# A change to a kernel

A Trainium2 kernel in raw Bass. Each change is traced through the code before it is run; then its result is given, and at the end why.

## The inputs

From the reference program:

~~~python
D_MODEL = 1024
BATCH = 1
SEQ = 256
DEPTH = 2
BRANCH_WIDTH = 512
N_BRANCHES = 3
SWA_Q_HEADS = 8
SWA_KV_HEADS = 2
SWA_GROUP = SWA_Q_HEADS // SWA_KV_HEADS
SWA_HEAD_DIM = BRANCH_WIDTH // SWA_Q_HEADS
WINDOW = 128
N_BUCKETS = 32
MAX_DISTANCE = 128
CONV_CHANNELS = BRANCH_WIDTH
CONV_WIDTH = 31
MLA_HEADS = 8
MLA_Q_RANK = 256
MLA_KV_RANK = 128
MLA_NOPE_DIM = 64
MLA_ROPE_DIM = 32
MLA_V_DIM = BRANCH_WIDTH // MLA_HEADS
ROPE_THETA = 10000.0
Q_BLOCK = 128
D_FF = 4 * D_MODEL
EPS = 1e-6
NEG_INF = -1e30
IN_SPLIT_SIZES = (
    SWA_Q_HEADS * SWA_HEAD_DIM,
    SWA_KV_HEADS * SWA_HEAD_DIM,
    SWA_KV_HEADS * SWA_HEAD_DIM,
    2 * CONV_CHANNELS,
    MLA_Q_RANK,
    MLA_KV_RANK,
    MLA_ROPE_DIM,
    N_BRANCHES * D_MODEL,
)
IN_COLS = sum(IN_SPLIT_SIZES)
IN_SPLIT_POINTS = tuple(sum(IN_SPLIT_SIZES[: i + 1]) for i in range(len(IN_SPLIT_SIZES) - 1))
GRID_W = 64
CTX_LEN = 256
RET_HEADS = 4
RET_DK = 128
RET_DV = 128
RET_CHUNK = 128
NA_HEADS = 8
def setup_inputs(seed=0):
    out = dict(first_inputs(seed))
    for name, value in second_inputs(seed + 1).items():
        if name != "x":
            out[name + "_2"] = value
    return out
def setup_inputs(seed=0):
    import zlib
    import numpy as np
    out = dict(_drawn_inputs(seed))
    spreads = {}
    factors = {'swa_sinks': 7.705,
     'g_q_norm': 8.0,
     'g_kv_norm': 4.817,
     'b_dw': 2.871,
     'b_conv_ln': 5.753,
     'ctx_2': 3.421,
     'b_mod_2': 5.042,
     'ab_log_decay_2': 28.64,
     'ab_rpb_2': 64.0,
     'pool_scale_2': 5.812,
     'moe_b_r1_2': 40.706,
     'moe_b_r2_2': 46.406}
    for name, (base, spread) in spreads.items():
        noise = np.random.default_rng([zlib.crc32(name.encode()), seed]).standard_normal(out[name].shape)
        drawn = base * np.exp(spread * noise) if base else spread * noise
        out[name] = jnp.asarray(drawn.astype(out[name].dtype))
    for name, factor in factors.items():
        out[name] = (out[name] * factor).astype(out[name].dtype)
    return out
~~~

## The kernel

This version passes the check below. Parts that the changes do not touch are left out, as marked.

~~~python
from contextlib import ExitStack
import numpy as np
import concourse.bass as bass
from concourse import mybir
F32 = mybir.dt.float32
F32R = mybir.dt.float32r
I32 = mybir.dt.int32
ALU = mybir.AluOpType
ACT = mybir.ActivationFunctionType
AX = mybir.AxisListType
P = 128
T = 256
# ... lines 13 to 26 left out
EXPERTS, GROUPS, PER_GROUP = 32, 4, 8
RET = 4
GRID = 64
POOL_SIZES = (2, 4, 8, 16)
CW = 4096
RING = 4
# ... lines 33 to 35 left out
GATE_UNITS = {u: 12 + i for i, u in enumerate((0, 1, 2, 3, 4, 6, 8, 10, 12, 14))}
MOD_UNITS = {u: i for i, u in enumerate((1, 3, 5, 7, 9, 11, 13, 15, 16, 17))}
# ... lines 38 to 46 left out
PLACE = {what: n for n, what in enumerate(layer_order())}
LAYER_CHUNKS = len(PLACE)
C_AB = LAYERS * LAYER_CHUNKS
C_ABOUT = C_AB + AB_CHUNKS
C_POOL = C_ABOUT + 2
N_CHUNKS = C_POOL + 1
EXPERT_CHUNKS = 3
GROUP_OF = 4
# ... lines 55 to 60 stand in the diff
    return chunk_of(layer, "in", pair // 2)
def chunk_mlp(layer):
    return chunk_of(layer, "mlp")
BRANCH_ORDER = (0, 2, 1)
def columns(spec):
    at, out = 0, {}
    for name, n in spec:
        out[name] = (at, at + n)
        at += n
    return out, at
# ... lines 71 to 76 left out
CONST, N_CONST = columns([
    ("ident", P), ("ones", P), ("mask_cur", P), ("mask_prev", P), ("lower", P),
    ("swap64", P), ("before", P), ("slot_no", SLOTS), ("full", MAX_ROUNDS), ("na_mask", GRID), ("rope_freq", 1), ("rope_sign", 1), ("sum4", 2), ("left_f", 2), ("left_b", 2),
# ... lines 80 to 89 left out
def shape_constants():
# ... lines 91 to 100 left out
    put("before", p[:, None] < p[None, :])
    put("slot_no", np.arange(SLOTS)[None, :])
    put("full", SLOTS * np.arange(MAX_ROUNDS)[None, :])
# ... lines 104 to 130 left out
    cos, sin = np.cos(ang).T, np.sin(ang).T
    put2("axial_cos", np.concatenate([cos, cos]))
    put2("axial_sin", np.concatenate([-sin, sin]))
    counts = np.zeros((P, 4, T), np.float32)
    for g, w in enumerate(POOL_SIZES):
# ... lines 136 to 141 stand in the diff
        self.sems, self.count, self.at = {}, {}, {}
        self.engine, self.owner = None, {}
    def sem(self, kind):
        if kind not in self.sems:
            self.sems[kind] = self.stack.enter_context(self.nc.semaphore(kind))
        return self.sems[kind]
    def give(self, ins, kind, *key):
        assert self.owner.setdefault(kind, self.engine) == self.engine, f"{kind}: one engine raises a semaphore"
        self.count[kind] = self.count.get(kind, 0) + 1
        if key:
            self.at[(kind, *key)] = (kind, self.count[kind])
        ins.then_inc(self.sem(kind), 1)
        return self.count[kind]
    def note(self, event, kind, value):
        self.at[event] = (kind, value)
    def of(self, *event):
        if self.counted:
            return self.counted[event]
        return self.at.get(event, ("not_counted_yet", 1))
    def wait(self, eng, *event):
        kind, value = self.of(*event)
        eng.wait_ge(self.sem(kind), value)
    def base(self, kind, value=None):
# ... lines 165 to 167 left out
def two_blocks_kernel(nc, stream, experts, tokens, ctx_tokens, params, consts, consts2, pool_counts, positions,
                      na_bias, out, counted):
    stack = ExitStack()
    with stack:
        def sb(name, shape, dt=F32):
            return stack.enter_context(nc.sbuf_tensor(name, shape, dt))
        S = Signals(nc, stack, counted)
        shared = {"ring": [P, RING, CW], "h": [P, KT, T], "scratch": [P, KT, T], "arena": [P, 14464], "smax": [P, 6, 512]}
        with ExitStack() as first_names:
            whole = {n: first_names.enter_context(nc.sbuf_tensor(n, v, F32)) for n, v in shared.items()}
        split = {n: sb(f"{n}_split", v, F32R) for n, v in shared.items()}
        ring = whole["ring"]
        x = sb("x", [P, KT, T])
        h = whole["h"]
        scratch = whole["scratch"]
        wide = sb("wide", [P, 8192])
        arena = whole["arena"]
        smax = whole["smax"]
        stat = sb("stat", [P, 2, 512])
        small = sb("small", [P, 384])
# ... lines 188 to 190 left out
        banks = [stack.enter_context(nc.psum_tensor(f"bank{i}", [P, 512], F32)) for i in range(4)]
# ... lines 192 to 195 left out
        def cst(name, i=0, n=None):
            a, b = CONST[name]
            return con[:, a + i:(b if n is None else a + i + n)]
        ident, ones = cst("ident"), cst("ones")
        def carve(tensor, spec):
            at, views = 0, {}
            for name, *dims in spec:
                n = int(np.prod(dims))
                v = tensor[:, at:at + n]
                if len(dims) > 1:
                    v = v.rearrange("p (a b) -> p a b", a=dims[0])
                views[name] = v
                at += n
            return views
        A = carve(arena, [("qa", 4, T), ("ka", T), ("va", 2, P), ("cq", 2, T), ("ckv", T), ("qn", 4, T),
# ... lines 211 to 214 left out
        HI = carve(split["arena"], [("up", 2, CW // 2), ("down", 2, CW // 2)])
        B = carve(arena, [("rq", 4, T), ("rk", 4, T), ("rv", 2, 512), ("nq", 4, T), ("nk", 4, T),
                          ("nv", 2, 512), ("rg", 4, T), ("rkc", 2, 512), ("rvc", 2, 512), ("nkc", 4, T),
                          ("nvc", 2, 512), ("yn", 4, T), ("con2", N_CONST2)])
        PL = carve(arena, [("pad", 1, T + 16), ("lvl", 2, T + 16), ("z", KT, T), ("counts", 4, T)])
        gates = wide[:, 0:24 * T].rearrange("p (a b) -> p a b", a=24)
# ... lines 221 to 227 stand in the diff
        rounds_i = sb("rounds", [P, 2], I32)
        hid = smax
        def flat2(v):
            return v.rearrange("p a b -> p (a b)")
        def rounds_of(eng, i):
            S.wait(eng, "rounds", i)
            return eng.value_load(rounds_i[0:1, 0:1], min_val=1, max_val=MAX_ROUNDS)
# ... lines 235 to 242 left out
        def bank_of(*fill):
            kind_bank = S.of("bank", *fill)
            return banks[kind_bank[1] % 4]
        def open_bank(pe, *fill):
            b = fills["n"] % 4
            last = fills["free"][b]
            if last is not None:
                S.wait(pe, "read", *last)
# ... lines 251 to 253 left out
            return banks[b]
# ... lines 255 to 262 left out
        def _(sp):
            S.engine = "sync"
            def load_chunk(n, frees=None):
                if n >= RING:
                    S.wait(sp, "chunk_used", n - RING)
                if n == C_POOL:
# ... lines 269 to 286 stand in the diff
                more = sp.value_load(rounds_i[0:1, 1:2], min_val=0, max_val=MAX_ROUNDS - 1)
                with sp.If(more > 0):
                    with sp.Fori(0, more) as rnd:
                        with sp.Fori(0, TURNS) as g:
                            turn(rnd * TURNS + g + TURNS, g)
            sp.dma_start(con[:, :], consts).then_inc(S.sem("consts_landed"), 16)
            sp.dma_start(x[:, :, :], tokens).then_inc(S.sem("tokens_landed"), 16)
            sp.dma_start(par[:, :], params).then_inc(S.sem("params_landed"), 16)
            n = 0
            while n < N_CHUNKS:
                mlp = [l for l in range(LAYERS) if n == chunk_mlp(l) + RING]
                if n == C_POOL:
                    load_experts(0)
                if mlp:
                    kind, done = S.of("mlp_done_base", mlp[0])
                    with sp.Fori(0, MLP_CHUNKS // 4 - 1) as i:
                        for j in range(4):
                            sp.wait_ge(S.sem("mlp_chunk_done"), i * 4 + (done + j + 1))
                            src = stream[bass.ds(i * 4 + (n + j), 1), :, :].rearrange("a p c -> p (a c)")
                            sp.dma_start(ring[:, (n + j) % RING, :], src)\
                              .then_inc(S.sem(f"slot_landed{(n + j) % RING}"), 16)
                    n += MLP_CHUNKS - RING
# ... lines 309 to 312 left out
            S.wait(sp, "x_normed", "post", 1, 1)
            sp.dma_start(out, x[:, :, :]).then_inc(S.sem("stored"), 16)
            sp.wait_ge(S.sem("stored"), 16)
        @block.gpsimd
        def _(pool):
            S.engine = "gpsimd"
            pool.dma_start(pos_i[:, :], positions).then_inc(S.sem("positions_landed"), 16)
# ... lines 320 to 327 stand in the diff
            S.wait(pool, "x_normed", "final")
            pool.dma_start(scratch[:, :, :], ctx_tokens).then_inc(S.sem("ctx_landed"), 16)
            S.wait(pool, "x_normed", "post", 0, 0)
            pool.dma_start(PL["counts"], pool_counts.rearrange("p (a b) -> p a b", a=4))\
# ... lines 332 to 334 left out
        def _(pe):
            S.engine = "tensor"
            def chunk(n):
                pe.wait_ge(S.sem(f"slot_landed{n % RING}"), 16 * (n // RING + 1))
                return ring[:, n % RING, :]
            def used_with(n, kind, value):
                S.note(("chunk_used", n), kind, value)
            def product(dst, terms, first=True):
                for i, (a, b) in enumerate(terms):
                    mm = pe.matmul(dst, a, b, start=(first and i == 0), stop=(i == len(terms) - 1))
                return mm
            def over_features(src, tiles, *fill, halves=1, squares_of=None):
                bank = open_bank(pe, *fill)
                if squares_of:
                    for k in range(0, tiles[0], 2):
                        S.wait(pe, "squares", *squares_of, k // 2)
                        for q in range(k, k + 2):
                            mm = pe.matmul(bank[:, 0:T], ones, src(0, q), start=(q == 0), stop=(q == tiles[0] - 1))
                    filled(mm, *fill)
                    return
                for j in range(halves):
                    mm = product(bank[:, j * T:(j + 1) * T], [(ones, src(j, k)) for k in range(tiles[j])])
                filled(mm, *fill)
            def rms_sum(tag):
                over_features(lambda j, k: scratch[:, k, :], [KT], "sum", *tag, squares_of=tag)
            def transposed(dst, src):
                return pe.transpose(dst, src, ident)
            def column_pair(src, n, col, *fill):
                w = chunk(n).rearrange("p (k c) -> p k c", k=KT)
                bank = open_bank(pe, *fill)
                for j in range(2):
                    c = (col + j) * P
                    mm = product(bank[:, j * T:(j + 1) * T], [(w[:, k, c:c + P], src[:, k, :]) for k in range(KT)])
                filled(mm, *fill)
            pe.wait_ge(S.sem("consts_landed"), 16)
            def in_pair(l, pair):
# ... lines 371 to 373 left out
                for j in range(2):
                    c = ((pair % 2) * 2 + j) * P
                    if pair == 2 and j == 1:
                        for t in range(2):
                            mm = product(bank[:, T + t * P:T + (t + 1) * P],
                                         [(h[:, k, t * P:(t + 1) * P], w[:, k, c:c + P]) for k in range(KT)])
                    elif not (pair == 4 and j == 1):
                        mm = product(bank[:, j * T:(j + 1) * T], [(w[:, k, c:c + P], h[:, k, :]) for k in range(KT)])
                filled(mm, "in", l, pair)
                used_with(n, *S.at[("filled", "in", l, pair)])
            def latent_up(l):
# ... lines 385 to 390 left out
                for i in range(2):
                    bank = open_bank(pe, "qn", l, i)
                    for j in range(2):
                        c = (2 * i + j) * P
                        mm = product(bank[:, j * T:(j + 1) * T], [(wq[:, k, c:c + P], cq[:, k, :]) for k in range(2)])
# ... lines 396 to 432 left out
            def turn(l, u):
                S.wait(pe, "probs", l, u)
                bank = open_bank(pe, "t", l, u)
                for i in range(3):
                    mm = transposed(bank[:, i * P:(i + 1) * P], smax[:, u % 4, i * P:(i + 1) * P])
                filled(mm, "t", l, u)
# ... lines 439 to 462 left out
            def to_model(src, chunk_at, wait_for, *fill):
# ... lines 464 to 488 left out
            def mlp(l):
# ... lines 490 to 511 left out
                def down(i, j):
                    slot = (n0 + j) % RING
                    pe.wait_ge(S.sem("mlp_low"), i * 8 + (lb + 2 * j + 2))
                    pe.wait_ge(S.sem("mlp_hidden"), i * 4 + (rb + j + 1))
                    lo = split["ring"][:, slot, 2048:4096].rearrange("p (f c) -> p f c", f=2)
                    hi = HI["down"][:, j % 2, :].rearrange("p (f c) -> p f c", f=2)
                    for f in range(2):
                        v = slice(f * T, (f + 1) * T)
                        for m in range(KT):
                            c = slice(m * P, (m + 1) * P)
                            mm = three(sums[m // 2][:, (m % 2) * T:(m % 2 + 1) * T], hi[:, f, c], lo[:, f, c],
                                       split["smax"][:, 2 + j % 2, v], split["smax"][:, 4 + j % 2, v], False, False)
                    mm.then_inc(S.sem("mlp_chunk_done"), 1)
# ... lines 525 to 658 left out
            for i in range(2):
                bank = open_bank(pe, "ret", i)
                for j in range(2):
# ... lines 662 to 666 left out
                    at = smax[:, 2 + hd, :]
# ... lines 668 to 671 left out
            for what, src in (("sum", lambda hd: B["rkc"].rearrange("p a (b t) -> p (a b) t", b=2)[:, hd, :]),
                              ("sum2", lambda hd: scratch[:, hd, :])):
                for i in range(2):
# ... lines 675 to 679 left out
                    for j in range(2):
                        mm = product(bank[:, j * T:(j + 1) * T], [(ones, src(2 * i + j))])
                    filled(mm, what, "head", i)
            def na_scores(u):
# ... lines 684 to 690 left out
                product(bank[:, 0:T], [(q, B["nk"][a:a + HD, hd // 2, :])])
                mm = product(bank[:, T:2 * T], [(q, B["nkc"][a:a + HD, hd // 2, :])])
# ... lines 693 to 699 left out
            def na_weigh(u):
# ... lines 701 to 704 left out
                mm = product(sums[u // 4][a:a + HD, t * P:(t + 1) * P],
# ... lines 706 to 718 left out
            to_model(lambda k: (B["rg"] if k < 4 else B["yn"])[:, k % 4, :], lambda half: C_ABOUT + half,
                     [("ret_ready", 0), ("y_ready", "na")], "ab_out")
            def layer_norm_sums(i, s):
                S.wait(pe, "added", i, s)
                over_features(lambda j, k: x[:, k, :], [KT], "sum", "post", i, s)
                over_features(lambda j, k: scratch[:, k, :], [KT], "sum2", "post", i, s, squares_of=("post", i, s))
            def moe(i):
                S.wait(pe, "h_ready", "mod", i, 1)
                bank = open_bank(pe, "router", i)
                for t in range(2):
                    mm = product(bank[:, t * 64:t * 64 + 36],
                                 [(h[:, k, t * P:(t + 1) * P], prm("w_router", (i * KT + k) * 36, 36)) for k in range(KT)])
                filled(mm, "router", i)
                for t in range(2):
                    for half in range(2):
                        bank = open_bank(pe, "rows", i, t, half)
                        for k in range(4):
                            mm = transposed(bank[:, k * P:(k + 1) * P], h[:, 4 * half + k, t * P:(t + 1) * P])
                        filled(mm, "rows", i, t, half)
                zero_sums("x_added", 1, "mlp") if i == 0 else zero_sums("added", 0, 1)
                S.wait(pe, "members", i)
                bank = open_bank(pe, "rank", i)
                product(bank[:, 0:32], [(cst("before"), member[:, 0, :])])
                product(bank[:, 32:64], [(ones, member[:, 0, :]), (cst("before"), member[:, 1, :])])
                filled(product(bank[:, 64:96], [(ones, member[:, 0, :]), (ones, member[:, 1, :])]), "rank", i)
                S.wait(pe, "rows_kept", i, 1, 1)
                banks_free()
                def raised(kind, it, add, per_turn):
                    pe.wait_ge(S.sem(f"moe{i}_{kind}"), it * per_turn + add)
# ... lines 748 to 765 stand in the diff
                        w = landed(it, 3 * e + c).rearrange("p (k c) -> p k c", k=4)
                        for kk in range(4):
# ... lines 768 to 810 stand in the diff
                fills["n"] = 0
                fills["free"] = [None] * 4
            layer_norm_sums(0, 0)
            moe(0)
            layer_norm_sums(0, 1)
            w = chunk(C_POOL)[:, 0:2048].rearrange("p (g k c) -> p g k c", g=4, k=2)
            for g in range(4):
                S.wait(pe, "pooled", g)
                bank = open_bank(pe, "pool", g)
                for j in range(2):
                    mm = product(bank[:, j * T:(j + 1) * T],
                                 [(w[:, g, k, j * P:(j + 1) * P], PL["z"][:, 2 * g + k, :]) for k in range(2)])
                filled(mm, "pool", g)
            used_with(C_POOL, *S.at[("filled", "pool", 3)])
            layer_norm_sums(1, 0)
            moe(1)
            layer_norm_sums(1, 1)
        @block.scalar
        def _(act):
# ... lines 830 to 835 left out
            def copy_out(dst, src, kind, key, fill, scale=None):
                bank = take(act, *fill)
                ins = act.activation(dst, src(bank), ACT.Copy, scale=1.0 if scale is None else scale)
                read(kind, S.give(ins, kind, *key), *fill)
            def first_steps():
# ... lines 841 to 848 left out
                act.activation(A["sin"], scratch[:, 0, :], ACT.Sin)
                S.give(act.activation(A["cos"], scratch[:, 1, :], ACT.Sin, bias=float(np.pi / 2)), "rope_tables", 0)
            def copy_mod(l, c):
# ... lines 852 to 857 left out
                S.give(act.activation(A["mod_rows"][:, c % 2, :], bank[:, :], ACT.Copy), "mod_copied", l, c)
# ... lines 859 to 871 left out
            def turned(l, u, n):
# ... lines 873 to 875 left out
                ins = act.activation(smax[:, 4 + u % 2, 0:n], bank[:, 0:n], ACT.Copy)
# ... lines 877 to 887 left out
            def block_1(l):
# ... lines 889 to 951 left out
                def high(i, j, part):
                    slot = (n0 + j) % RING
                    act.wait_ge(S.sem(f"slot_landed{slot}"), i * 16 + 16 * ((n0 + j) // RING + 1))
# ... lines 955 to 957 left out
                    act.activation(HI[("up", "down")[part]][:, j % 2, :], ring[:, slot, 2048 * part:2048 * part + 2048],
                                   ACT.Copy).then_inc(S.sem("mlp_high"), 1)
                def step(i, last=False):
                    for j in range(4):
# ... lines 962 to 966 left out
                        act.activation(hid[:, j % 2, :], banks[j][:, :], ACT.Relu).then_inc(S.sem("relued"), 1)
# ... lines 968 to 993 left out
            for d, name in enumerate(("dec_f", "dec_b")):
# ... lines 995 to 998 left out
            for d, name in enumerate(("left_f", "left_b")):
                for hd in range(RET):
                    ins = act.activation(small[:, 96 + 2 * (4 * d + hd):98 + 2 * (4 * d + hd)], cst(name), ACT.Exp,
# ... lines 1002 to 1031 left out
            for u in range(16 + 3):
# ... lines 1033 to 1038 left out
                if 2 <= u < 18:
                    turned("na", u - 2, 512)
                if u >= 3 and (u - 3) % 4 == 3:
                    pair = (u - 3) // 4
                    S.wait(act, "filled", "y", "na", pair)
                    ins = act.activation(B["yn"][:, pair, :], sums[pair][:, 0:T], ACT.Copy)
                    if pair == 3:
                        S.give(ins, "y_ready", "na")
            def moe(i):
                for t in range(2):
                    for half in range(2):
                        copy_out(M["by_token"][:, t, 512 * half:512 * half + 512], lambda b: b[:, :], "rows_kept",
                                 (i, t, half), ("rows", i, t, half))
                S.wait(act, "router_shifted", i)
                S.give(act.activation(small[:, 0:8], small[:, 0:8], ACT.Exp), "router_exps", i)
                S.wait(act, "top_shifted", i)
                S.give(act.activation(small[:, 8:10], small[:, 8:10], ACT.Exp), "top_exps", i)
# ... lines 1056 to 1070 stand in the diff
            root(("post", 1, 0))
            moe(1)
            root(("post", 1, 1))
        @block.vector
        def _(dve):
# ... lines 1076 to 1086 left out
            def squares(src, tag, tiles=KT):
                for k in range(0, tiles, 2):
                    v = flat(src[:, k:k + 2, :])
                    S.give(dve.tensor_tensor(flat(scratch[:, k:k + 2, :]), v, v, ALU.mult), "squares", *tag, k // 2)
# ... lines 1091 to 1110 left out
            def first_steps():
# ... lines 1112 to 1115 left out
                turns = scratch[:, 3, :]
                link(dve.tensor_copy(A["pk"], pos_i[:, 0:T]))
                link(dve.tensor_scalar(scratch[:, 0, :], A["pk"], cst("rope_freq"), None, ALU.mult))
                link(dve.tensor_scalar(turns, scratch[:, 0, :], float(1 / (2 * np.pi)), 12582912.0, ALU.mult, ALU.add))
                link(dve.tensor_scalar(turns, turns, -12582912.0, None, ALU.add))
                c1 = 6.28125
                link(dve.scalar_tensor_tensor(out=scratch[:, 0, :], in0=turns, scalar=-c1, in1=scratch[:, 0, :],
                                              op0=ALU.mult, op1=ALU.add))
                link(dve.scalar_tensor_tensor(out=scratch[:, 0, :], in0=turns, scalar=-float(2 * np.pi - c1),
                                              in1=scratch[:, 0, :], op0=ALU.mult, op1=ALU.add))
                link(dve.tensor_scalar(scratch[:, 0, :], scratch[:, 0, :], 3.1415925, -3.1415925, ALU.min, ALU.max))
                link(dve.tensor_scalar(scratch[:, 1, :], scratch[:, 0, :], -1.0, None, ALU.mult))
                give_link(dve.tensor_tensor(scratch[:, 1, :], scratch[:, 0, :], scratch[:, 1, :], ALU.min), "angles", 0)
                S.wait(dve, "rope_tables", 0)
                link(dve.tensor_scalar(A["sin"], A["sin"], cst("rope_sign"), None, ALU.mult))
                S.wait(dve, "decay_ln", 0)
                link(dve.tensor_scalar(one_minus, small[:, 32:40], -1.0, 1.0, ALU.mult, ALU.add))
                link(dve.tensor_scalar(equal, one_minus, 0.0, None, ALU.is_equal))
# ... lines 1134 to 1176 left out
            def conv_taps(l, n):
                i = conv_at.setdefault(l, 0)
                for i in range(i, min(i + n, TAPS * CT)):
                    tap, j = i // CT, i % CT
                    acc = A["conv"][:, j, :]
                    src = A["u"][:, j, tap:tap + T]
# ... lines 1183 to 1359 left out
                    ins = dve.tensor_tensor(flat(split["scratch"][:, 2 * i:2 * i + 2, :]), v,
                                            flat(split["h"][:, 2 * i:2 * i + 2, :]).bitcast(F32), ALU.subtract)
# ... lines 1362 to 1372 left out
                    dve.tensor_tensor(split["ring"][:, slot, 2048 * part:2048 * part + 2048], v,
                                      HI[("up", "down")[part]][:, j % 2, :].bitcast(F32), ALU.subtract)\
# ... lines 1375 to 1434 left out
            for which in ("rk", "rq"):
                for i in range(2):
                    bank = take(dve, "swap", which, i)
                    src = B[which][:, 2 * i:2 * i + 2, :]
# ... lines 1439 to 1465 left out
            for hd in range(RET):
                bank = take(dve, "att", hd)
                at = smax[:, 2 + hd, :]
# ... lines 1469 to 1550 left out
            def one_hot(dst, vals, top, rank, tmp, tmp1, n):
# ... lines 1552 to 1555 left out
                link(dve.tensor_tensor(dst, tmp, tmp1.unsqueeze(2).to_broadcast([P, 2, n]), ALU.is_equal))
            def route(i):
# ... lines 1558 to 1573 left out
                one_hot(oh4, g, m4, cst("rank4").rearrange("p (a b) -> p a b", a=2), tmp4, c4, GROUPS)
                S.give(dve.tensor_tensor(small[:, 0:8].rearrange("p (a b) -> p a b", a=2), g,
                                         m4.unsqueeze(2).to_broadcast([P, 2, 4]), ALU.subtract), "router_shifted", i)
                for t in range(2):
                    ins = dve.tensor_tensor(prod[:, t], lg[:, t, 4:36].rearrange("p (g e) -> p g e", g=4),
                                            oh4[:, t].unsqueeze(2).to_broadcast([P, 4, 8]), ALU.mult)
                link(ins)
                link(dve.tensor_reduce(le, prod.rearrange("p t g e -> p t e g"), AX.X, ALU.add))
                rank8 = cst("rank8").rearrange("p (a b) -> p a b", a=2)
# ... lines 1583 to 1588 left out
                for t in range(2):
                    ins = dve.tensor_tensor(member[:, t, :].rearrange(by_group, g=4),
                                            tmp8[:, t].unsqueeze(1).to_broadcast([P, 4, 8]),
                                            oh4[:, t].unsqueeze(2).to_broadcast([P, 4, 8]), ALU.mult)
# ... lines 1593 to 1600 left out
                link(dve.tensor_tensor(oh1, oh1, w1.unsqueeze(2).to_broadcast([P, 2, 8]), ALU.mult))
                link(dve.tensor_tensor(oh2, oh2, w2.unsqueeze(2).to_broadcast([P, 2, 8]), ALU.mult))
                link(dve.tensor_tensor(oh1, oh1, oh2, ALU.add))
                for t in range(2):
                    ins = dve.tensor_tensor(weight_of[:, t, :].rearrange(by_group, g=4),
                                            oh1[:, t].unsqueeze(1).to_broadcast([P, 4, 8]),
                                            oh4[:, t].unsqueeze(2).to_broadcast([P, 4, 8]), ALU.mult)
                link(ins)
                bank = take(dve, "rank", i)
                dve.scalar_tensor_tensor(out=flat2(rank), in0=bank[:, 0:64], scalar=1.0, in1=flat2(member),
# ... lines 1611 to 1613 left out
                read("dve_read", n, "rank", i)
                dve.wait_ge(S.sem("dve_read"), n)
                link(dve.tensor_scalar(flat2(rank), flat2(rank), -1.0, None, ALU.add))
                link(dve.tensor_scalar(small[:, 16:16 + MAX_ROUNDS], cst("full"), fullest, None, ALU.is_lt))
                link(dve.tensor_reduce(more[:, 0:1], small[:, 16:16 + MAX_ROUNDS], AX.X, ALU.add))
                link(dve.tensor_scalar(more[:, 0:1], more[:, 0:1], 1.0, None, ALU.max))
                link(dve.tensor_scalar(more[:, 1:2], more[:, 0:1], -1.0, None, ALU.add))
                give_link(dve.tensor_copy(rounds_i[:, :], more), "rounds", i)
            def moe(i):
# ... lines 1623 to 1650 stand in the diff
                S.wait(dve, "moe_summed", i)
                residual(i, 1, 5, lambda b: (sums[b], None), None)
                post_norm(i, 1)
            moe(0)
            give_link(modulate(h, x, 1, 0, 1), "h_ready", "mod", 1, 0)
# ... lines 1656 to 1658 left out
            for k in range(KT):
                g = k // 2
                link(dve.tensor_copy(pad[:, 8:8 + T], h[:, k, :]))
                cur, at, left, right = pad, 8, 1, 0
                lo, hi = 0, T + 16
                for level in range(g + 1):
                    half = POOL_SIZES[level] // 2
                    left, right = (1, 0) if level == 0 else (half // 2, half // 2)
# ... lines 1667 to 1683 left out
            moe(1)
# ... lines 1685 to 1690 left out
def pack_weights(a):
    out = np.zeros((N_CHUNKS, P, CW), np.float32)
    def put(n, v, at=0):
        v = v.reshape(P, -1)
        out[n, :, at:at + v.shape[1]] = v
    r = np.arange
    for l in range(LAYERS):
# ... lines 1698 to 1707 left out
        for i, cols in enumerate(tiles):
# ... lines 1709 to 1725 left out
        for half in range(2):
            put(chunk_of(l, "out", half), w[:, :, 512 * half:512 * half + 512])
        up, down = by_partition(a["w_up"][l]), by_partition(a["w_down"][l])
# ... lines 1729 to 1737 left out
    for c, at in enumerate(order):
        put(C_AB + c, w[:, :, at:at + 512])
    w = by_partition(a["ab_w_out_2"][0])
    for half in range(2):
# ... lines 1742 to 1773 left out
def pack_neighbour_bias(rpb):
    out = np.zeros((P, HEADS, 6, GRID), np.float32)
    for p in range(P):
        half, qc = p // GRID, p % GRID
# ... lines 1778 to 1798 left out
    ins = {}
    for name, (shape, dtype) in shapes.items():
        ins[name] = nc.dram_tensor(f"in_{name}", shape, mybir.dt.from_np(dtype), kind="ExternalInput").ap()
# ... lines 1802 to 1809 left out
    for _ in range(2):
        nc = bacc.Bacc("TRN2", target_bir_lowering=False, num_devices=1)
        ins, out = program(nc, shapes)
# ... lines 1813 to 1816 left out
~~~

## The check

Each version is built for the chip and then run in the instruction-level simulator with its race detector on. The run must end, and the outputs must be finite and agree with the reference within bounds. A version can fail by a data race, a semaphore race, a deadlock, NaN or inf, wrong values, a read of memory that it has not written, or a refusal by the build. The simulator fills memory that was never written with NaN and refuses most reads of bytes that still belong to an earlier tile.

## Change 1, to the kernel above

~~~diff
--- before.py
+++ after.py
@@ -55,6 +55,7 @@
 TURNS = EXPERTS // GROUP_OF
 SLOTS = 64
 MAX_ROUNDS = T // SLOTS
+EXPERT_RING = 6
 def chunk_of(layer, what, n=0):
     return LAYER_CHUNKS * layer + PLACE[what, n]
 def chunk_in(layer, pair):
@@ -136,6 +137,7 @@
         lo, hi = np.clip(t - w // 2, 0, T), np.clip(t + w - w // 2, 0, T)
         counts[:, g] = 1.0 / (hi - lo)
     return c, c2, counts.reshape(P, 4 * T)
+FREED_BY = ("half_done", "up_done", "down_done")
 class Signals:
     def __init__(self, nc, stack, counted):
         self.nc, self.stack, self.counted = nc, stack, counted
@@ -221,7 +223,13 @@
         wbias = wide[:, 24 * T:32 * T].rearrange("p (h a b) -> p h a b", h=HEADS, a=2)
         W2 = carve(wide, [("nbias", HEADS, 6 * GRID), ("decay", RET, 384), ("qd", 8, T), ("state", 8, P)])
         M = carve(wide, [("by_token", 2, D), ("gathered", KT, GROUP_OF * SLOTS), ("place", 2, GROUP_OF * SLOTS),
-                         ("weighted", 2, GROUP_OF * 2 * SLOTS), ("turned", 512), ("y", 512), ("silu", T), ("hidden", T)])
+                         ("weighted", 2, GROUP_OF * 2 * SLOTS), ("turned", 2, 512), ("y", 512), ("silu", T), ("hidden", T)])
+        M2 = carve(scratch.rearrange("p a b -> p (a b)"),
+                   [("place", 2, GROUP_OF * SLOTS), ("weighted", 2, GROUP_OF * 2 * SLOTS)])
+        gathered = [M["gathered"], h]
+        placed_at = [M["place"], M2["place"]]
+        weighted_at = [M["weighted"], M2["weighted"]]
+        expert_slots = [ring[:, 0, :], ring[:, 1, :], ring[:, 2, :], arena[:, 4096:8192], arena[:, 8192:12288], ring[:, 3, :]]
         weight_of = smax[:, 0, 0:64].rearrange("p (t e) -> p t e", t=2)
         member = smax[:, 0, 64:128].rearrange("p (t e) -> p t e", t=2)
         rank = smax[:, 0, 128:192].rearrange("p (t e) -> p t e", t=2)
@@ -269,18 +277,19 @@
                     S.wait(sp, "moe_summed", 0)
                 sp.dma_start(ring[:, n % RING, :], stream[n]).then_inc(S.sem(f"slot_landed{n % RING}"), 16)
             def load_experts(i):
-                S.wait(sp, "chunk_used", C_POOL - 1 if i == 0 else C_POOL)
-                def turn(it, turn_no):
+                def turn(it, turn_no, first=False):
                     for q in range(EXPERT_CHUNKS * GROUP_OF):
                         e, t = q // EXPERT_CHUNKS, q % EXPERT_CHUNKS
-                        if t == 0:
-                            sp.wait_ge(S.sem(f"moe{i}_down_done"), it * 4 + (e + 1))
-                        else:
-                            sp.wait_ge(S.sem(f"moe{i}_up_done"), it * 4 + (e + 2))
+                        if first and i and q == EXPERT_RING - 1:
+                            S.wait(sp, "chunk_used", C_POOL)
+                        sp.wait_ge(S.sem(f"moe{i}_{FREED_BY[t]}"), it * 4 + (e + 1))
                         n = i * EXPERTS * EXPERT_CHUNKS + q
                         src = experts[bass.ds(turn_no * 12 + n, 1), :, :].rearrange("a p c -> p (a c)")
-                        sp.dma_start(ring[:, q % RING, :], src).then_inc(S.sem(f"moe{i}_landed{q % RING}"), 16)
-                turn(0, 0)
+                        sp.dma_start(expert_slots[q % EXPERT_RING], src)\
+                          .then_inc(S.sem(f"moe{i}_landed{q % EXPERT_RING}"), 16)
+                if i == 0:
+                    S.wait(sp, "chunk_used", C_POOL - 1)
+                turn(0, 0, first=True)
                 with sp.Fori(1, TURNS) as g:
                     turn(g, g)
                 S.wait(sp, "rounds", i)
@@ -320,8 +329,8 @@
             S.give(pool.memset(cond[:, :, :], 0.0), "cond_zeroed", 0)
             S.give(pool.memset(A["u"][:, :, 0:30], 0.0), "pad_zeroed", "conv")
             for i in range(2):
-                for j, kind in enumerate(("down_done", "down_done", "up_done", "up_done")):
-                    pool.memset(small[:, 120 + 4 * i + j:121 + 4 * i + j], 0.0).then_inc(S.sem(f"moe{i}_{kind}"), 1)
+                for j, kind in enumerate(FREED_BY + FREED_BY):
+                    pool.memset(small[:, 112 + 6 * i + j:113 + 6 * i + j], 0.0).then_inc(S.sem(f"moe{i}_{kind}"), 1)
             S.wait(pool, "x_added", 1, "mlp")
             pool.dma_start(B["con2"], consts2).then_inc(S.sem("consts2_landed"), 16)
             pool.dma_start(W2["nbias"], na_bias).then_inc(S.sem("na_bias_landed"), 16)
@@ -748,18 +757,15 @@
                 def give(ins, kind):
                     ins.then_inc(S.sem(f"moe{i}_{kind}"), 1)
                 def landed(it, q):
-                    raised(f"landed{q % RING}", it, 16 * (q // RING + 1), 48)
-                    return ring[:, q % RING, :]
-                def gather(it):
-                    raised("placed", it, 1, 1)
-                    for j in range(4):
-                        bank = banks[3 - j]
-                        for a in range(2):
-                            k = 2 * j + a
-                            mm = product(bank[:, a * T:(a + 1) * T],
-                                         [(M["by_token"][:, t, k * P:(k + 1) * P], M["place"][:, t, :]) for t in range(2)])
-                        give(mm, "gather_done")
-                def gate_up(it, e):
+                    raised(f"landed{q % EXPERT_RING}", it, 16 * (q // EXPERT_RING + 1), 32)
+                    return expert_slots[q % EXPERT_RING]
+                def gather(buf, j, bank):
+                    for a in range(2):
+                        k = 2 * j + a
+                        mm = product(bank[:, a * T:(a + 1) * T],
+                                     [(M["by_token"][:, t, k * P:(k + 1) * P], placed_at[buf][:, t, :]) for t in range(2)])
+                    give(mm, "gather_done")
+                def gate_up(it, e, buf):
                     if e == 0:
                         raised("gather_kept", it, 4, 4)
                     for c in range(2):
@@ -768,43 +774,55 @@
                             k = 4 * c + kk
                             for half in range(2):
                                 mm = pe.matmul(banks[0][64 * half:64 * half + 64, :],
-                                               M["gathered"][:, k, e * SLOTS:(e + 1) * SLOTS],
+                                               gathered[buf][:, k, e * SLOTS:(e + 1) * SLOTS],
                                                w[:, kk, 512 * half:512 * half + 512], start=(k == 0), stop=(k == KT - 1))
-                    give(mm, "up_done")
-                def turn(it, e):
+                        give(mm, FREED_BY[c])
+                def turn(it, e, buf):
                     raised("hidden", it, e + 1, 4)
                     for j in range(2):
                         transposed(banks[1][:, j * P:(j + 1) * P], M["hidden"][:, j * P:(j + 1) * P])
                     for t in range(2):
                         mm = transposed(banks[1][:, T + t * P:T + (t + 1) * P],
-                                        M["weighted"][:, t, 2 * e * SLOTS:2 * (e + 1) * SLOTS])
+                                        weighted_at[buf][:, t, 2 * e * SLOTS:2 * (e + 1) * SLOTS])
                     give(mm, "turn_done")
                 def down(it, e):
                     raised("turned", it, e + 1, 4)
                     w = landed(it, 3 * e + 2).rearrange("p (k c) -> p k c", k=4)
                     for k in range(4):
-                        hT = M["turned"][:, (k % 2) * P + (k // 2) * 64:(k % 2) * P + (k // 2) * 64 + 64]
+                        at = (k % 2) * P + (k // 2) * 64
                         for half in range(2):
-                            mm = pe.matmul(banks[2][64 * half:64 * half + 64, :], hT, w[:, k, 512 * half:512 * half + 512],
-                                           start=(k == 0), stop=(k == 3))
+                            mm = pe.matmul(banks[2][64 * half:64 * half + 64, :], M["turned"][:, e % 2, at:at + 64],
+                                           w[:, k, 512 * half:512 * half + 512], start=(k == 0), stop=(k == 3))
                     give(mm, "down_done")
-                def spread(it, e):
-                    raised("y_kept", it, e + 1, 4)
+                def spread(before):
                     for m in (0, 4, 1, 5, 2, 6, 3, 7):
                         a, c = 64 * (m // 4), (m % 4) * P
                         pe.matmul(sums[m // 2][:, (m % 2) * T:(m % 2 + 1) * T], M["y"][a:a + 64, c:c + P],
-                                  M["turned"][a:a + 64, T:2 * T], start=False, stop=False, skip_group_check=True)
-                with pe.Fori(0, rounds_of(pe, i)) as rnd:
-                    with pe.Fori(0, TURNS) as g:
-                        it = rnd * TURNS + g
-                        gather(it)
-                        for e in range(GROUP_OF):
-                            gate_up(it, e)
-                            if e:
-                                spread(it, e - 1)
-                            turn(it, e)
-                            down(it, e)
-                        spread(it, GROUP_OF - 1)
+                                  M["turned"][a:a + 64, before, T:2 * T], start=False, stop=False, skip_group_check=True)
+                def experts_of(it, buf, last=False):
+                    for e in range(GROUP_OF):
+                        gate_up(it, e, buf)
+                        if not last:
+                            if e == 0:
+                                raised("placed", it, 2, 1)
+                            raised("gather_kept", it, 4 + e, 4)
+                            gather(1 - buf, e, banks[3])
+                        turn(it, e, buf)
+                        raised("y_kept", it, e + 1, 4)
+                        spread((e + 1) % 2)
+                        down(it, e)
+                rounds = rounds_of(pe, i)
+                with pe.Fori(0, rounds) as rnd:
+                    raised("placed", rnd, 1, TURNS)
+                    for j in range(4):
+                        gather(0, j, banks[3 - j])
+                    with pe.Fori(0, TURNS // 2 - 1) as g:
+                        for b in range(2):
+                            experts_of(rnd * TURNS + g * 2 + b, b)
+                    experts_of(rnd * TURNS + (TURNS - 2), 0)
+                    experts_of(rnd * TURNS + (TURNS - 1), 1, last=True)
+                pe.wait_ge(S.sem(f"moe{i}_y_kept"), rounds * EXPERTS + 1)
+                spread(1)
                 for b in range(4):
                     mm = pe.matmul(sums[b][:, :], S_zero, con[:, 0:512], start=False, stop=True, skip_group_check=True)
                 S.give(mm, "moe_summed", i)
@@ -1056,15 +1074,12 @@
                 with act.Fori(0, rounds_of(act, i)) as rnd:
                     with act.Fori(0, TURNS) as g:
                         it = rnd * TURNS + g
-                        for j in range(4):
-                            act.wait_ge(S.sem(f"moe{i}_gather_done"), it * 4 + (j + 1))
-                            act.activation(flat2(M["gathered"][:, 2 * j:2 * j + 2, :]), banks[3 - j][:, :], ACT.Copy)\
-                               .then_inc(S.sem(f"moe{i}_gather_kept"), 1)
                         for e in range(GROUP_OF):
                             act.wait_ge(S.sem(f"moe{i}_up_done"), it * 4 + (e + 3))
                             act.activation(M["silu"], banks[0][:, 0:T], ACT.Silu).then_inc(S.sem(f"moe{i}_silued"), 1)
                             act.wait_ge(S.sem(f"moe{i}_turn_done"), it * 4 + (e + 1))
-                            act.activation(M["turned"], banks[1][:, :], ACT.Copy).then_inc(S.sem(f"moe{i}_turned"), 1)
+                            act.activation(M["turned"][:, e % 2, :], banks[1][:, :], ACT.Copy)\
+                               .then_inc(S.sem(f"moe{i}_turned"), 1)
             root(("post", 0, 0))
             moe(0)
             root(("post", 0, 1))
@@ -1623,28 +1638,46 @@
                 give_link(modulate(h, x, i, 3, 4), "h_ready", "mod", i, 1)
                 scale_x()
                 route(i)
+                def place(it, g, buf):
+                    four = [P, GROUP_OF, SLOTS]
+                    for t in range(2):
+                        ranks = rank[:, t, bass.ds(g * 4, 4)].unsqueeze(2).to_broadcast(four)
+                        ins = dve.tensor_tensor(placed_at[buf][:, t, :].rearrange("p (e s) -> p e s", e=GROUP_OF),
+                                                cst("slot_no").unsqueeze(1).to_broadcast(four), ranks, ALU.is_equal)
+                    ins.then_inc(S.sem(f"moe{i}_placed"), 1)
+                    dve.wait_ge(S.sem(f"moe{i}_placed"), it + 1)
+                    twice = [P, GROUP_OF, 2, SLOTS]
+                    for t in range(2):
+                        w = weight_of[:, t, bass.ds(g * 4, 4)].unsqueeze(2).unsqueeze(3).to_broadcast(twice)
+                        at = placed_at[buf][:, t, :].rearrange("p (e s) -> p e s", e=GROUP_OF).unsqueeze(2)
+                        ins = dve.tensor_tensor(weighted_at[buf][:, t, :].rearrange("p (e a s) -> p e a s", e=GROUP_OF, a=2),
+                                                at.to_broadcast(twice), w, ALU.mult)
+                def keep_gathered(it, j, buf, bank):
+                    dve.wait_ge(S.sem(f"moe{i}_gather_done"), it * 4 + (j + 1))
+                    dve.tensor_copy(flat2(gathered[buf][:, 2 * j:2 * j + 2, :]), bank[:, :])\
+                       .then_inc(S.sem(f"moe{i}_gather_kept"), 1)
+                def experts_of(it, g, buf, last=False):
+                    if not last:
+                        place(it + 1, g + 1, 1 - buf)
+                    for e in range(GROUP_OF):
+                        dve.wait_ge(S.sem(f"moe{i}_silued"), it * 4 + (e + 1))
+                        dve.tensor_tensor(M["hidden"], banks[0][:, T:2 * T], M["silu"], ALU.mult)\
+                           .then_inc(S.sem(f"moe{i}_hidden"), 1)
+                        if not last:
+                            keep_gathered(it + 1, e, 1 - buf, banks[3])
+                        dve.wait_ge(S.sem(f"moe{i}_down_done"), it * 4 + (e + 3))
+                        dve.tensor_copy(M["y"], banks[2][:, :]).then_inc(S.sem(f"moe{i}_y_kept"), 1)
+                dve.memset(M["turned"][:, 1, :], 0.0)
+                dve.memset(M["y"], 0.0).then_inc(S.sem(f"moe{i}_y_kept"), 1)
                 with dve.Fori(0, rounds_of(dve, i)) as rnd:
-                    with dve.Fori(0, TURNS) as g:
-                        it = rnd * TURNS + g
-                        four = [P, GROUP_OF, SLOTS]
-                        for t in range(2):
-                            ranks = rank[:, t, bass.ds(g * 4, 4)].unsqueeze(2).to_broadcast(four)
-                            ins = dve.tensor_tensor(M["place"][:, t, :].rearrange("p (e s) -> p e s", e=GROUP_OF),
-                                                    cst("slot_no").unsqueeze(1).to_broadcast(four), ranks, ALU.is_equal)
-                        ins.then_inc(S.sem(f"moe{i}_placed"), 1)
-                        dve.wait_ge(S.sem(f"moe{i}_placed"), it + 1)
-                        twice = [P, GROUP_OF, 2, SLOTS]
-                        for t in range(2):
-                            w = weight_of[:, t, bass.ds(g * 4, 4)].unsqueeze(2).unsqueeze(3).to_broadcast(twice)
-                            place = M["place"][:, t, :].rearrange("p (e s) -> p e s", e=GROUP_OF).unsqueeze(2)
-                            dve.tensor_tensor(M["weighted"][:, t, :].rearrange("p (e a s) -> p e a s", e=GROUP_OF, a=2),
-                                              place.to_broadcast(twice), w, ALU.mult)
-                        for e in range(GROUP_OF):
-                            dve.wait_ge(S.sem(f"moe{i}_silued"), it * 4 + (e + 1))
-                            dve.tensor_tensor(M["hidden"], banks[0][:, T:2 * T], M["silu"], ALU.mult)\
-                               .then_inc(S.sem(f"moe{i}_hidden"), 1)
-                            dve.wait_ge(S.sem(f"moe{i}_down_done"), it * 4 + (e + 3))
-                            dve.tensor_copy(M["y"], banks[2][:, :]).then_inc(S.sem(f"moe{i}_y_kept"), 1)
+                    place(rnd * TURNS, 0, 0)
+                    for j in range(4):
+                        keep_gathered(rnd * TURNS, j, 0, banks[3 - j])
+                    with dve.Fori(0, TURNS // 2 - 1) as g:
+                        for b in range(2):
+                            experts_of(rnd * TURNS + g * 2 + b, g * 2 + b, b)
+                    experts_of(rnd * TURNS + (TURNS - 2), TURNS - 2, 0)
+                    experts_of(rnd * TURNS + (TURNS - 1), TURNS - 1, 1, last=True)
                     dve.tensor_scalar(flat2(rank), flat2(rank), -float(SLOTS), None, ALU.add)\
                        .then_inc(S.sem(f"moe{i}_ranks_left"), 1)
                     dve.wait_ge(S.sem(f"moe{i}_ranks_left"), rnd + 1)
~~~

### Trace

1. The hunks, in order.
- `EXPERT_RING = 6`; `FREED_BY` adds semaphore `half_done`.
- `M["turned"]` doubles; `M2` is carved from `scratch`; `gathered[1]` is `h`; six `expert_slots`: ring 0, 1, 2, arena 4096:8192, arena 8192:12288, ring 3.
- Sync `load_experts`: one wait per chunk on `FREED_BY[t]` at `it*4+e+1`; the `chunk_used` waits move; semaphores `landed0..5`.
- Pool: six priming memsets per layer in `small[:, 112:124]`.
- PE: `landed` steps 32 a turn; the next turn's gather goes to `banks[3]`; `spread` runs one expert late.
- ScalarE loses the gather copies and writes `turned[:, e % 2]`.
- VectorE gains `place`, `keep_gathered`, two memsets and the unrolled loop.

2. Space. `rows` copies two 512-column halves, so D = 1024; KT = 8. `M` needs 2048 + 2048 + 512 + 1024 + 1024 + 512 + 256 + 256 = 7680 of 8192 columns. `M2` needs 512 + 1024 = 1536 of 2048. Arena slots end at 12288 of 14464. `h` is [P, 8, 256], the shape of `gathered`. All fit.

3. Slot reuse on sync. Chunk q uses slot q % 6, so its previous tenant has the same t and sits two experts earlier. With global expert G = 4·it + e, sync needs a count of G+1. Two priming increments make that G−1 real ones, that is experts 0..G−2. G = 0, 1 pass on priming; G = 2 waits for expert 0; G = 31 waits for expert 29. `give(mm, FREED_BY[c])` sits on the last matmul that reads chunk c. The Trainium skill, "TensorE: Matmul & The Clock Gate", states that matmuls start and end in program order, so that increment covers the chunk. Each slot lands twice a turn, 32 counts; `landed` asks 16 for q < 6 and 32 for q ≥ 6, plus `it*32`. Only one DMA per `landed` semaphore is in flight.

4. First loads into arena and ring 3. For i = 0, sync waits `chunk_used` of `C_POOL - 1`. The arena slots cover `nq`'s end through `yn` (ending at 11264) and part of `con2`. Those were last read before or by the `ab_out` matmuls, which note that event in lines left out. For i = 1, slots 0–4 go out after the `C_POOL` load, which waited `moe_summed` 0, and q = 5 waits `chunk_used` of `C_POOL`. `PL` ends at 272 + 544 + 2048 + 1024 = 3888, below 4096. Whether `C_POOL % 4` is 3 depends on `LAYER_CHUNKS` and `AB_CHUNKS`, which are left out.

5. Priming columns. The memsets write 112..123. The Exp writes `96 + 2*(4d+hd)` up to d = 1, hd = 3: columns 110:112. No overlap there; other users of `small` are partly left out.

6. Gather counts, round 0. PE gathers turn 0 into banks 3, 2, 1, 0 after `placed >= 1`; `gather_done` becomes 1..4 and VectorE raises `gather_kept` 1..4. `gate_up(0,0)` waits 4 before writing `banks[0]`, which also frees `banks[1]`. In `experts_of(it)`, gather e waits `gather_kept >= 4it+4+e`, which covers the copy that last read `banks[3]`. `keep_gathered(it+1, e)` waits `4(it+1)+e+1`, which that gather gives. Turn 7 skips both, so a round totals 32 of each and 8 of `placed`. Round 1 waits `placed >= 9`, matching `place(8, 0, 0)`.

7. Can the engines block each other? PE: gate_up(G), gather, wait `hidden` G+1, turn, wait `y_kept` G+1, spread, wait `turned` G+1, down. VectorE: hidden(G), keep, wait `down_done` G+3, copy y. `y_kept` G+1 is the memset plus copies 0..G−1, all earlier on VectorE. ScalarE's `up_done` wait at G+3 is two primes plus expert G. The final `rounds*32 + 1` equals the total. No cycle forms.

8. Is `h` overwritten while still read? The first write is `keep_gathered(1, 0, 1)`, after a `gather_done` raised by a matmul later than the router and `rows` reads of `h`. In later turns the write to `gathered[1-buf]` follows a gather issued after all `gate_up` of turn it−1. The next `modulate(h, ...)` follows `moe_summed`. These waits order it.

9. `place(it+1)` overwrites the buffers of turn it−1. It follows VectorE's wait on `down_done` for expert 3 of turn it−1, later on PE than the gather and `turn` reading them. `weighted_at` has no increment of its own, but `turn` waits `hidden`, raised by a later VectorE instruction of the same strict queue, the chain the earlier code printed. `M2` in `scratch` is first written after the `link` waits of `route`, and PE's `sum2` reads precede the router matmul that `route` consumes.

10. `turned` halves. ScalarE's copy G overwrites the half used by `down(G−2)` and by the spread inside step G−1; both precede `turn(G)` on PE, and the copy waits `turn_done` G+1. The spread in step G reads half (e+1) % 2, that of expert G−1, already waited for by `down(G−1)`. At G = 0 it reads zeros times zeros from the memsets, behind `y_kept >= 1`. ScalarE's first write of half 1 (G = 1) follows `turn_done` 2, after that wait. `turn(G)` rewrites `banks[1]` after `down(G−1)` waited `turned` G. `down(G)` rewrites `banks[2]` after `y_kept` G+1, and the y copy follows `down_done`, hence the spread.

11. The new memsets' neighbours. Before them stands `give_link(tensor_copy(rounds_i ...))`; after them `rounds_of(dve)`. `turned` half 1 is `wide` 6144:6656 and `y` is 6656:7168. In the earlier phase `W2["state"]` starts at 3072 + 1536 + 2048 = 6656, and its readers end before `ab_out`. For layer 1 the earlier readers end at `moe_summed` 0, which VectorE waited on. The first memset carries no increment; it is covered through the second's completion.

12. Is ScalarE's Silu write safe against the previous `hidden` read? It waits `up_done` of G, issued after `turn(G−1)` waited `hidden` G. The removed ScalarE block took only its `gather_done` waits, now on VectorE. VectorE reading fp32 PSUM is legal. `banks[3]` is read only between `gather_done` and `gather_kept`.

13. Later rounds. At the start of round 1, PE writes banks 3..0 after `placed >= 9`. VectorE raises it after all its reads of banks 0, 2, 3 in round 0; `banks[1]` was released by `turned` in `down(31)`; ScalarE's read of `banks[0]` precedes `hidden`. The `rank` shift follows waited `placed` reads. The spread of expert 31 happens at round 1, e = 0, from half 1; the last one is the closing `spread(1)`. PE now nests register arithmetic on `rounds` after the loop; the Trainium skill does not say whether that exceeds a builder limit.

14. Weighing. No printed count disagrees and no deadlock or unordered pair was found. The riskiest new access is the expert DMA into arena 4096:12288 and ring slots 0–2, closed by the `chunk_used` and `moe_summed` waits, provided `C_POOL` sits in slot 3. Next is the first memset, closed by `raised("y_kept", it, e + 1, 4)`. A data race there is the possible failure; the forecast is a pass.

Verdict before the run: it passes the check (chance of passing: 73 in 100).

### Result

The version failed with a semaphore race.

~~~text
SemaphoreRace: PE (I-4794) increments semaphore 110:moe0_half_done from 2 to 3 and is not ordered after SP (I-307)'s wait for it >= 2, which can be met by Pool (I-873) (incremented it to 2) and also by this update: on hardware the wait may pass after either.
~~~

## Trying a fix

The first `give(mm, FREED_BY[0])` on PE raises `moe0_half_done` from 2 to 3. Of the expert loads it needs only `landed0` at 16. Sync issued that load after `half_done >= 1`, so its order covers one of Pool's two primings. The wait for 2 comes at q = 3, with no edge to that increment. PE's increment could therefore stand in for Pool's second one. The change set this off: the three-kind priming and the wait `it * 4 + (e + 1)`. Previously chunk 1 waited `up_done >= 2`, primed last. `up_done` (chunks 1 and 4) and `down_done` (2 and 5) have the same gap. One cure is that both primings precede PE's first increment. Waiting on sync before the first load serves every kind without depending on the order of Pool's memsets.

~~~diff
--- before.py
+++ after.py
@@ -290,4 +290,6 @@
                 if i == 0:
                     S.wait(sp, "chunk_used", C_POOL - 1)
+                for kind in FREED_BY:
+                    sp.wait_ge(S.sem(f"moe{i}_{kind}"), 2)
                 turn(0, 0, first=True)
                 with sp.Fori(1, TURNS) as g:
~~~

Every expert load now follows both primings of all three kinds, so each PE increment, which needs a landed load, is ordered after the increments that a later wait for 2 counts. The new waits are met by Pool's memsets alone, so no deadlock arises and no count or space changes. The remaining risk is a fault hidden behind the first one: the slot of `C_POOL`, and left-out users of `scratch`, `arena` or `small`. That keeps the chance below certainty. Chance of passing: 83 in 100.

The patched version passed the check.

The run confirms that order behind both primings satisfies the check; the patched version was not run on a chip. The patch cures the fault: both primings precede each first PE increment, so a wait for 2 counts only increments that PE's follow. It keeps the change's six slots, its thresholds and its late `spread`, and only holds the first expert load of each layer behind Pool's early memsets. The same added lines serve both layers, and the message had named only layer 0.

## Why change 1 failed

An increment that a wait did not count is safe when it is ordered after the wait, or after the increments that the wait counted. The rule is a settled point of the race detector; PE's first increment met neither half of it.

The passing kernel primed too, in the order down, down, up, up. Its wait for two `up_done` at q = 1 likely placed sync behind all four primings before PE's first increment.

The message is right that either increment may pass the wait, but by the code only the checker objects (not run on a chip): a count of G+1 holds at most two primings, hence at least G−1 PE increments, and q = 3 fills a slot that no expert has used.

The trace in hindsight. Step 3 stood on the spot: "G = 0, 1 pass on priming". It checked that the counts protect the slots, which holds, but assumed that only Pool could meet the wait for 2. It never asked whether PE's first increment follows that wait or both primings. Step 5 checked the priming columns, not the changed priming order.

Step 4 miscounts: `B` has twelve views of 1024 before `con2`, so `yn` ends at 12288, not 11264; the arena slots run from `nk` through `yn` and miss `con2`.

The risks of step 14, the arena loads and the first memset, stand unchanged in the patched version, where the check raised nothing.

To carry over. When a change reorders priming increments or shifts the thresholds on a semaphore that one engine primes and another raises, take each wait at or below the primed total and check that the first real increment follows either that wait or the primings that it counts.
